# A change to a kernel

A Trainium2 kernel in Tile. Each change is traced through the code before it is run; then its result is given, and at the end why.

## The inputs

From the reference program:

~~~python
D_MODEL = 1024
BATCH = 1
SEQ = 512
DEPTH = 1
HEAD_DIM = 64
N_ATTN_HEADS = 8
ATTN_WIDTH = N_ATTN_HEADS * HEAD_DIM
N_SGU_GROUPS = 8
SGU_GROUP_DIM = 64
SGU_WIDTH = N_SGU_GROUPS * SGU_GROUP_DIM
MIX_WIDTH = ATTN_WIDTH + SGU_WIDTH
IN_WIDTH = 3 * ATTN_WIDTH + 2 * SGU_WIDTH
DILATION_PATTERNS = ((128, 1), (512, 4), (2048, 16))
SGU_CHUNK = 128
ROPE_THETA = 500000.0
ROT_DIM = HEAD_DIM // 4
N_GROUPS = 4
EXPERTS_PER_GROUP = 8
TOP_K = 2
EXPERT_FF = 256
LN_EPS = 1e-5
NEG_INF = -1e30
DEEPNORM_ALPHA = (2 * DEPTH) ** 0.25
DEEPNORM_BETA = (8 * DEPTH) ** -0.25
kernel_name = "hybrid_dilated_attn_sgu_hmoe_deepnorm"
~~~

The reference program's inputs, by name, type and shape:

~~~text
x: float32 [1, 512, 1024]
positions: int32 [1, 512]
w_in: float32 [1, 1024, 2560]
sgu_ln_g: float32 [1, 512]
sgu_ln_b: float32 [1, 512]
w_spatial: float32 [1, 8, 128, 128]
b_spatial: float32 [1, 8, 128]
w_out: float32 [1, 1024, 1024]
ln1_g: float32 [1, 1024]
ln1_b: float32 [1, 1024]
w_group: float32 [1, 1024, 4]
b_group: float32 [1, 4]
w_expert: float32 [1, 4, 1024, 8]
b_expert: float32 [1, 4, 8]
w_gate_up: float32 [1, 4, 8, 1024, 512]
w_down: float32 [1, 4, 8, 256, 1024]
ln2_g: float32 [1, 1024]
ln2_b: float32 [1, 1024]
~~~

## The kernel

This version passes the check below. Parts that the changes do not touch are left out, as marked.

~~~python
import math
from contextlib import ExitStack
import numpy as np
import concourse.bass as bass
import concourse.tile as tile
from concourse import mybir
from concourse.masks import make_identity
F32 = mybir.dt.float32
F32R = mybir.dt.float32r
BF16 = mybir.dt.bfloat16
I32 = mybir.dt.int32
U32 = mybir.dt.uint32
AF = mybir.ActivationFunctionType
ALU = mybir.AluOpType
AX = mybir.AxisListType
PSUM = bass.MemoryType.PSUM
DRAM = bass.MemoryType.DRAM
S = 512
D = 1024
H = 8
HD = 64
NT = 4
KD = 8
# ... lines 24 to 30 stand in the diff
THETA = 500000.0
ROT = 16
BIG = 1.0e30
def row_bc(ap, n, parts=128):
    return bass.AP(tensor=ap.tensor, offset=ap.offset, ap=[[0, parts], [1, n]])
def rsqrt_dve(nc, pool, y, var, n, name):
    v = pool.tile([128, n], F32, name=name + "_v")
    s = pool.tile([128, n], F32, name=name + "_s")
    nc.vector.tensor_scalar(v, var, EPS, None, op0=ALU.add)
    nc.vector.tensor_scalar(y.bitcast(I32), v.bitcast(I32), 1, None, op0=ALU.logical_shift_right)
    nc.vector.tensor_scalar(y.bitcast(I32), y.bitcast(I32), -1, 0x5F3759DF, op0=ALU.mult, op1=ALU.add)
    for _ in range(4):
        nc.vector.scalar_tensor_tensor(s, y, -0.5, y, op0=ALU.mult, op1=ALU.mult)
        nc.vector.tensor_tensor(s, s, v, op=ALU.mult)
        nc.vector.scalar_tensor_tensor(y, s, 1.5, y, op0=ALU.add, op1=ALU.mult)
def layer(tc, I, out):
    nc = tc.nc
    pe, dve, act, pool_e, sp = nc.tensor, nc.vector, nc.scalar, nc.gpsimd, nc.sync
    x_d = I["x"][0].rearrange("(i p) d -> p i d", p=128)
    win_d = I["w_in"][0].rearrange("(k p) n -> p k n", p=128)
    wout_d = I["w_out"][0].rearrange("(k p) n -> p k n", p=128)
    wgu_d = I["w_gate_up"][0].rearrange("g e (p k) f -> (g e) p (k f)", p=128)
    wd_d = I["w_down"][0].rearrange("g e (p c) d -> (g e) p (c d)", p=128)
    out_d = out[0].rearrange("(i p) d -> p i d", p=128)
    stacks, late_p = {}, []
    def open_pool(name, side="left", space=None):
        es = ExitStack()
        kw = dict(name=name, bufs=1, side=side)
        if space != DRAM:
            kw["reuse_waits"] = "tile"
        if space is not None:
# ... lines 62 to 66 left out
        stacks.pop(name).close()
    order = tc.manual_schedule(engines={mybir.EngineType.PE})
    order.__enter__()
    const = open_pool("const")
    dram = open_pool("hscr", space=DRAM)
    mixp = open_pool("mixp")
    seq = open_pool("seq")
    sgp = open_pool("sgp")
    pj = open_pool("pj", side="right")
    ps_pj = open_pool("ps_pj", space=PSUM)
    ps_tp = open_pool("ps_tp", space=PSUM)
    ps_sc = open_pool("ps_sc", space=PSUM)
    def ps_acc():
        return ps_pj.tile([128, 512], F32, name="acc", bufs=4)
    def ps_t():
        return ps_tp.tile([128, 4, 128], F32, name="tp", bufs=2)
    def ps_s():
        return ps_sc.tile([128, 512], F32, name="sc", bufs=2)
    def bc(t, shape):
        return t.to_broadcast(shape)
# ... lines 87 to 93 stand in the diff
    BLK = [0, 512, 2048, 1536, 1024]
    raws = {}
    last_w = [None]
    def load_w(b, k, n=2):
        raw = pj.tile([128, 2, 512], F32, name="w_raw", bufs=4)
        for z in range(0, 2, n):
            last_w[0] = sp.dma_start(out=raw[:, z:z + n], in_=win_d[:, k + z:k + z + n, BLK[b]:BLK[b] + 512])
        raws[b, k] = raw[:, 0]
        raws[b, k + 1] = raw[:, 1]
    def load_x(i, n):
        sp.dma_start(out=x_sb[:, i, n * 512:n * 512 + 512], in_=x_d[:, i, n * 512:n * 512 + 512])
    act.preload_act_table(AF.Sin)
    load_x(0, 0)
    load_w(0, 0, 1)
    load_x(1, 0)
    load_w(0, 2, 1)
    load_x(2, 0)
    load_x(3, 0)
    load_w(0, 4)
    load_w(0, 6)
    for i in range(NT):
        load_x(i, 1)
    make_identity(nc, ident)
    xTh = pj.tile([128, KD, S], F32R, name="xTh")
    xTl = pj.tile([128, KD, S], F32R, name="xTl")
    xtp = {}
    def x_transpose(i, kk):
        tp = xtp[i, kk] = ps_t()
        for j in range(4):
            k = kk * 4 + j
            pe.transpose(out=tp[:, j], in_=x_sb[:, i, k * 128:(k + 1) * 128], identity=ident)
    def x_split(i, kk):
        tp = xtp[i, kk]
        hi = xTh[:, kk * 4:kk * 4 + 4, i * 128:(i + 1) * 128]
        act.activation(hi, tp, AF.Copy)
        dve.tensor_tensor(xTl[:, kk * 4:kk * 4 + 4, i * 128:(i + 1) * 128], tp, hi.bitcast(F32), op=ALU.subtract)
# ... lines 130 to 132 left out
    def rope_tables():
        pos_i = sgp.tile([4, 128], I32, name="pos_i")
        pool_e.dma_start(out=pos_i, in_=I["positions"].rearrange("a (i p) -> (a i) p", p=128))
        pos_f = sgp.tile([4, 128], F32, name="pos_f")
        dve.tensor_copy(pos_f, pos_i)
        tp = ps_t()
        pe.transpose(out=tp[:, 0, 0:4], in_=pos_f, identity=ident[0:4, 0:4])
# ... lines 140 to 151 left out
        for sh in (9, 21, 33, 45):
            c = math.floor(rest * 2.0 ** sh) / 2.0 ** sh
            parts.append(c)
# ... lines 155 to 157 left out
        dve.tensor_scalar(nrd, nrd, MAG, None, op0=ALU.subtract)
        dve.tensor_scalar(nhi, nrd, MAG * 2048.0, None, op0=ALU.add)
        dve.tensor_scalar(nhi, nhi, MAG * 2048.0, None, op0=ALU.subtract)
        dve.tensor_tensor(nlo, nrd, nhi, op=ALU.subtract)
# ... lines 162 to 168 left out
        dve.tensor_scalar(nrd, nrd, MAG, None, op0=ALU.subtract)
# ... lines 170 to 183 left out
    abias = seq.tile([128, 4, 128], F32, name="abias")
    def attention_bias():
# ... lines 186 to 190 left out
        pool_e.iota(ddel, pattern=[[-1, 128]], base=256, channel_multiplier=1, allow_small_or_imprecise_dtypes=True)
        for mt, md in ((m4, 4.0), (m16, 16.0)):
            dve.tensor_scalar(itmp, ddel, 1.0 / md, None, op0=ALU.mult)
            dve.tensor_scalar(mt, itmp, MAG, None, op0=ALU.add)
            dve.tensor_scalar(mt, mt, MAG, None, op0=ALU.subtract)
# ... lines 196 to 198 left out
        pool_e.affine_select(out=b_d, in_=lt, pattern=[[-1, 128]], compare_op=ALU.is_ge, fill=-BIG, base=0, channel_multiplier=1)
        dve.tensor_scalar(b_f, m4, 1.0, BIG, op0=ALU.subtract, op1=ALU.mult)
# ... lines 201 to 203 left out
        pool_e.affine_select(out=upm, in_=upm, pattern=[[1, 128]], compare_op=ALU.is_ge, fill=0.0, base=0, channel_multiplier=-1)
# ... lines 205 to 208 left out
    sg_g = sgp.tile([128, 512], F32, name="sg_g")
    sg_b = sgp.tile([128, 512], F32, name="sg_b")
    wsT = sgp.tile([128, 8, 128], F32, name="wsT")
    bsp = sgp.tile([128, 8], F32, name="bsp")
    bsp8 = sgp.tile([8, 128], F32, name="bsp8")
    ws = sgp.tile([128, 8, 128], F32, name="ws")
    def sgu_consts():
        pool_e.dma_start(out=sg_g, in_=row_bc(I["sgu_ln_g"], 512))
        pool_e.dma_start(out=sg_b, in_=row_bc(I["sgu_ln_b"], 512))
        pool_e.dma_start(out=bsp8, in_=I["b_spatial"][0])
        pool_e.dma_start(out=ws, in_=I["w_spatial"][0].rearrange("g t s -> t g s"))
        pool_e.affine_select(out=ws, in_=ws, pattern=[[0, 8], [-1, 128]], compare_op=ALU.is_ge, fill=0.0, base=0, channel_multiplier=1)
    def ws_transpose(gg):
        tp = ps_t()
        for j in range(4):
            pe.transpose(out=tp[:, j], in_=ws[:, gg * 4 + j], identity=ident)
        act.activation(wsT[:, gg * 4:gg * 4 + 4], tp, AF.Copy)
    def bsp_transpose():
        tp = ps_t()
        pe.transpose(out=tp[:, 0, 0:8], in_=bsp8, identity=ident[0:8, 0:8])
# ... lines 229 to 235 stand in the diff
    u_sb = sgp.tile([128, NT, 512], F32, name="u_sb")
    fill = {}
    def at(b, k, f, *a):
        fill.setdefault((b, k), []).append((f, a))
    def proj_block(b, evac, first=None):
        acc = [ps_acc() for _ in range(NT)]
        ws_ = {}
        def w(k):
            if k not in ws_:
                if (b, k) not in raws:
                    load_w(b, k)
                raw = raws[b, k]
                wh = pj.tile([128, 512], F32R, name="w_hi", bufs=6)
                wl = pj.tile([128, 512], F32R, name="w_lo", bufs=6)
                act.activation(wh, raw, AF.Copy)
                dve.tensor_tensor(wl, raw, wh.bitcast(F32), op=ALU.subtract)
                ws_[k] = wh, wl
            return ws_[k]
        def mm(i, k):
# ... lines 255 to 257 left out
            pe.matmul(acc[i], xh, wh, start=(k == 0), stop=False)
            pe.matmul(acc[i], xh, wl, start=False, stop=False)
            pe.matmul(acc[i], xl, wh, start=False, stop=(k == KD - 1))
        if first:
            first(w, mm)
        for k in range(KD // 2 if first else 0, KD):
            for i in range(NT):
                mm(i, k)
            for f, a in fill.pop((b, k), []):
                f(*a)
        for i in range(NT):
            evac(i, acc[i])
    def q_parts(i, tp):
        for par in range(2):
            act.activation(qs[par][i][half[par]], tp[half[par]], AF.Copy)
        for par in range(2):
            dve.tensor_tensor(qs[par][i][half[1 - par]], tp[half[par]], qs[par][i][half[par]].bitcast(F32), op=ALU.subtract)
    def k_parts(i, tp):
        s_ = slice(i * 128, i * 128 + 128)
# ... lines 277 to 286 stand in the diff
            tf = t.rearrange("p h e -> p (h e)")
            (act.copy if i % 2 else dve.tensor_copy)(tf, acc)
            r = t[:, :, 0:ROT].rearrange("p h (z e) -> p h z e", z=2)
            a = pj.tile([128, H, 2, 8], F32, name="rope_a", bufs=2)
            b = pj.tile([128, H, 2, 8], F32, name="rope_b", bufs=2)
            pool_e.tensor_tensor(a, r, bc(cos2[:, i:i + 1], [128, H, 2, 8]), op=ALU.mult)
            for z in range(2):
                pool_e.tensor_tensor(b[:, :, z], r[:, :, 1 - z], bc(sin2[:, i:i + 1, z], [128, H, 8]), op=ALU.mult)
            pool_e.tensor_tensor(r, a, b, op=ALU.add)
            def tr():
                tp = ps_t()
                for j in range(4):
                    pe.transpose(out=tp[:, j], in_=tf[:, j * 128:(j + 1) * 128], identity=ident)
                parts(i, tp)
            at(nb, 3 + i, tr)
        return f
    mv = sgp.tile([128, NT, 2], F32, name="mv")
    def vs_evac(i, acc):
        act.activation(vs_sb[:, i], acc, AF.Gelu)
        st = sgp.tile([128, 6], F32, name="st", bufs=2)
        dve.bn_stats(st, vs_sb[:, i])
        dve.bn_aggr(mv[:, i], st)
    def sgu_norm():
        rs = sgp.tile([128, NT], F32, name="rs")
        var4 = sgp.tile([128, NT], F32, name="var4")
        dve.tensor_copy(var4, mv[:, :, 1])
        rsqrt_dve(nc, sgp, rs, var4, NT, "sgu")
        for i in range(NT):
            dve.scalar_tensor_tensor(vs_sb[:, i], vs_sb[:, i], mv[:, i, 0:1], sg_g, op0=ALU.subtract, op1=ALU.mult)
            dve.scalar_tensor_tensor(vs_sb[:, i], vs_sb[:, i], rs[:, i:i + 1], sg_b, op0=ALU.mult, op1=ALU.add)
    def sgu_z(gg):
        zp = ps_tp.tile([128, 2, NT, 64], F32, name="tp", bufs=2)
        for z in range(2):
            g = gg * 2 + z
            pe.matmul(zp[:, z], wsT[:, g], vs_sb[:, :, g * 64:(g + 1) * 64], start=True, stop=True)
        for z in range(2):
            g = gg * 2 + z
            us = u_sb[:, :, g * 64:(g + 1) * 64]
            dve.scalar_tensor_tensor(us, zp[:, z], bsp[:, g:g + 1], us, op0=ALU.add, op1=ALU.mult)
    def sgu_tr(i):
        tp = ps_t()
        for j in range(4):
            pe.transpose(out=tp[:, j], in_=u_sb[:, i, j * 128:(j + 1) * 128], identity=ident)
        hi = mT[i][:, 0, 4:8]
        act.activation(hi, tp, AF.Copy)
        dve.tensor_tensor(mT[i][:, 1, 4:8], tp, hi.bitcast(F32), op=ALU.subtract)
    PTs, outs = {}, {}
    def softmax(h, i, sc):
        hp, par = h // 2, h % 2
# ... lines 336 to 342 stand in the diff
                                 -0.125, 3.0e38, ALU.add, ALU.min, st4[:, 0:1])
        act.activation(P[:, 0:n], P[:, 0:n], AF.Exp, bias=st4[:, 0:1], scale=-1.0, accum_out=st4[:, 1:2])
        dve.reciprocal(st4[:, 2:3], st4[:, 1:2])
        pool_e.tensor_tensor(P[:, 0:n], P[:, 0:n], bc(st4[:, 2:3], [128, n]), op=ALU.mult)
        return P
    units = [(h, i) for hp in range(4) for i in (0, 2, 1, 3) for h in (2 * hp, 2 * hp + 1)]
    LOOK = 5
    EARLY = 5
    Ps = {}
    def start_unit(z):
        if z < len(units):
            Ps[z] = softmax(*units[z], ps_s())
    def first_half(w, mm):
        seg = tc.manual_schedule(engines={mybir.EngineType.DVE, mybir.EngineType.Activation})
        seg.__enter__()
        w(0)
        wt = ps_t()
        for z in range(6):
            pe.transpose(out=wt[:, z % 4], in_=ident, identity=ident)
        x_transpose(0, 0)
        for z in range(4):
            pe.transpose(out=wt[:, z % 4], in_=ident, identity=ident)
# ... lines 365 to 373 left out
                w(3)
                x_split(*nxt.pop(0))
            else:
                x_transpose(*nxt[0])
                mm(i, 1)
                x_split(*nxt.pop(0))
            mm(i, 2)
            if i > 0:
                x_transpose(*nxt[0])
            mm(i, 3)
            if i > 0:
                x_split(*nxt.pop(0))
                w(min(3 + i, 5))
        for f in (rope_tables, attention_bias):
            at(0, 4, f)
        at(0, 4, seg.__exit__, None, None, None)
    proj_block(0, rope_evac(q_parts, 1), first_half)
    proj_block(1, rope_evac(k_parts, 2))
    sgu_consts()
# ... lines 393 to 399 stand in the diff
    for gg in range(4):
        at(4, 3 + gg // 2, sgu_z, gg)
    at(4, 5, sgu_tr, 0)
    at(4, 6, sgu_tr, 1)
    act.preload_act_table(AF.Exp)
# ... lines 405 to 414 stand in the diff
    close_pool("sgp")
    NSLOT = 20
    slots = [None] * NSLOT
    wq = []
    def wslots(a, b, side):
        p = open_pool(f"w{a}", side=side)
        for z in range(a, b):
            slots[z] = lambda z=z: p.tile([128, 2048], F32, name=f"wc{z}")
        return p
    def wslots_in(p, z, tag):
        slots[z] = lambda: p.tile([128, 2048], F32, name=f"wc{z}", tag=tag)
    w0 = wslots(0, 6, "right")
    wo_raw = w0.tile([128, 4, 512], F32, name="wo_raw")
    wslots_in(w0, 11, "wo_raw")
    ln1_g = w0.tile([128, D], F32, name="ln1_g")
    for i, z in enumerate((12, 13, 15, 18)):
        wslots_in(mixp, z, f"mT{i}")
    def wfill(n):
        for src in srcs[len(wq):n]:
            t = slots[len(wq) % NSLOT]()
            if isinstance(t, list):
                for z in range(2):
                    sp.dma_start(out=t[z], in_=src[:, z * D:z * D + D])
            else:
                sp.dma_start(out=t, in_=src)
                t = [t[:, z * D:z * D + D] for z in range(2)]
            wq.append(t)
    srcs = []
    for p in range(NPAIR):
        gu = [wgu_d[2 * p + z][:, c * 2048:(c + 1) * 2048] for c in range(2) for z in range(2)]
        dn = [wd_d[2 * p + z] for z in range(2)]
        srcs += gu + dn
    opA = open_pool("opA", side="right")
    KORD = [4, 5, 6, 7, 0, 1, 2, 3]
# ... lines 449 to 452 left out
    def wo_load(n, k):
        sp.dma_start(out=wo_raw[:, k % 4], in_=wout_d[:, k, n * 512:n * 512 + 512])
    def wo_split(n, k):
        z = KORD.index(k)
        wh, wl = woh[n, k], wol[n, k] = wo[z // 2][:, z % 2 * 2], wo[z // 2][:, z % 2 * 2 + 1]
        act.activation(wh, wo_raw[:, k % 4], AF.Copy)
        e = dve if n or z in (2, 6) else pool_e
        e.tensor_tensor(wl, wo_raw[:, k % 4], wh.bitcast(F32), op=ALU.subtract)
# ... lines 461 to 470 left out
    wfill(6)
    def op_mm(acc, n, i, k):
        wh, wl = woh[n, k], wol[n, k]
        first, last = k == KORD[0], k == KORD[-1]
        mh, ml = mT[i][:, 0, k], mT[i][:, 1, k]
        pe.matmul(acc, mh, wh, start=first, stop=False)
        pe.matmul(acc, mh, wl, start=False, stop=False)
        pe.matmul(acc, ml, wh, start=False, stop=last)
# ... lines 479 to 481 left out
    def early_loads():
        sp.dma_start(out=wr[:, :, 0:4], in_=I["w_group"][0].rearrange("(k p) g -> p k g", p=128))
        for g in range(4):
            sp.dma_start(out=wr[:, :, 8 + 8 * g:16 + 8 * g], in_=I["w_expert"][0, g].rearrange("(k p) e -> p k e", p=128))
        sp.dma_start(out=ln1_g, in_=row_bc(I["ln1_g"], D))
    aw = open_pool("aw")
    late_p.append(aw)
    def pv_pair(hp):
        outs[hp] = ps_s() if hp == 2 else ps_acc()
        for j in range(NT):
            for par in range(2):
                h = 2 * hp + par
                a = 16 - 4 * j if par else 5 * j
                pe.matmul(outs[hp][half[par], j * 128:512], v_sb[:, j, h * 64:(h + 1) * 64],
                          PTs[hp][:, a:a + 4 - j].rearrange("p a b -> p (a b)"), start=(j == 0), stop=(j == NT - 1))
        o = outs[hp].rearrange("p (i s) -> p i s", i=NT)
        for i in range(NT):
            act.activation(mT[i][:, 0, hp], o[:, i], AF.Copy)
            dve.tensor_tensor(mT[i][:, 1, hp], o[:, i], mT[i][:, 0, hp].bitcast(F32), op=ALU.subtract)
    def finish_unit(z):
        h, i = units[z]
        hp, par = h // 2, h % 2
        if hp not in PTs:
            PTs[hp] = aw.tile([128, 20, 128], F32, name="PT", bufs=2)
        tp = ps_t()
        P = Ps.pop(z)
        for j in range(i + 1):
            pe.transpose(out=tp[:, i - j if par else j], in_=P[:, j * 128:(j + 1) * 128], identity=ident)
        a, d = (16 - 4 * i, 5) if par else (i, 4)
        (act.copy if z % 2 else dve.tensor_copy)(PTs[hp][:, a:a + d * i + 1:d], tp[:, 0:i + 1])
# ... lines 512 to 515 left out
    def op_first(i, kk):
        if i not in accs:
            accs[i] = ps_acc() if i < 2 else ps_s()
# ... lines 519 to 523 left out
    for z in range(len(units)):
        start_unit(z + LOOK)
        for _ in range(FZ.count(z)):
# ... lines 527 to 538 left out
    close_pool("seq")
    keep_p = open_pool("keep")
    w7 = wslots(6, 11, "left")
    ln1_b = w7.tile([128, D], F32, name="ln1_b")
    slots[19] = lambda: [p.tile([128, D], F32, name=f"wc19{n[-1]}", tag=n) for p, n in ((w0, "ln1_g"), (w7, "ln1_b"))]
# ... lines 544 to 555 left out
    sp.dma_start(out=gb8[:, 0], in_=I["ln1_g"][0].rearrange("(k p) -> k p", p=128))
    sp.dma_start(out=gb8[:, 1], in_=I["ln1_b"][0].rearrange("(k p) -> k p", p=128))
    pool_e.memset(lb, -BIG)
    pool_e.dma_start(out=lb[:, 0:4], in_=row_bc(I["b_group"], 4))
    pool_e.dma_start(out=lb[:, 8:40], in_=row_bc(I["b_expert"], 32))
    pool_e.dma_start(out=ln1_b, in_=row_bc(I["ln1_b"], D))
    def router_weights():
        tp = ps_t()
        for z in range(2):
            pe.transpose(out=tp[:, z, 0:8], in_=gb8[:, z], identity=ident[0:8, 0:8])
# ... lines 566 to 568 left out
    def router_sums():
        cp = ps_s()
# ... lines 571 to 575 left out
    def resid(i, n, acc):
        xs = x_sb[:, i, n * 512:(n + 1) * 512]
        dve.scalar_tensor_tensor(xs, xs, ALPHA, acc, op0=ALU.mult, op1=ALU.add)
        dve.bn_stats(st1[:, i, n], xs)
    def r_transpose(i, n):
        rTs[i, n] = op.tile([128, 4, 128], F32, name="rT", bufs=2)
        tp = ps_t()
        for j in range(4):
            k = n * 4 + j
            pe.transpose(out=tp[:, j], in_=x_sb[:, i, k * 128:(k + 1) * 128], identity=ident)
        act.copy(rTs[i, n], tp)
    def logit_mm(i, n):
        if n == 0:
            lps[i] = ps_s()
# ... lines 590 to 592 left out
    def ln1_stats(i):
        mv1 = op.tile([128, 6], F32, name="mv1", bufs=4)
        mv1s[i] = mv1
        dve.bn_aggr(mv1[:, 0:2], st1[:, i])
        act.activation(mv1[:, 2:3], mv1[:, 1:2], AF.Sqrt, bias=eps)
        dve.tensor_scalar(mv1[:, 4:5], mv1[:, 0:1], -1.0, None, op0=ALU.mult)
        dve.reciprocal(mv1[:, 3:4], mv1[:, 2:3])
        dve.tensor_tensor(mv1[:, 5:6], mv1[:, 4:5], mv1[:, 3:4], op=ALU.mult)
    def ln1_apply(i, cut):
        mv1 = mv1s[i]
        cs = [slice(a, b) for a, b in ((cut, 512), (max(cut, 512), D)) if a < b]
        for c in cs:
            xs = x_sb[:, i, c]
            act.activation(xs, xs, AF.Identity, bias=mv1[:, 5:6], scale=mv1[:, 3:4])
        for c in cs:
            xs = x_sb[:, i, c]
            pool_e.tensor_tensor(xs, xs, ln1_g[:, c], op=ALU.mult)
            pool_e.tensor_tensor(xs, xs, ln1_b[:, c], op=ALU.add)
    def ln1_rest(i, cut, part=None):
        mv1 = mv1s[i]
        xs = x_sb[:, i, 0:cut]
        if part in (None, 0):
            dve.scalar_tensor_tensor(xs, xs, mv1[:, 0:1], ln1_g[:, 0:cut], op0=ALU.subtract, op1=ALU.mult)
        if part in (None, 1):
            dve.scalar_tensor_tensor(xs, xs, mv1[:, 3:4], ln1_b[:, 0:cut], op0=ALU.mult, op1=ALU.add)
    def h_out(i):
        sp.dma_start(out=h_dram[i * 128:(i + 1) * 128, :], in_=x_sb[:, i])
# ... lines 620 to 625 left out
        pool_e.iota(t, pattern=pattern, base=base, channel_multiplier=cm, allow_small_or_imprecise_dtypes=True)
# ... lines 627 to 633 left out
    iota_p = iota("iota_p", [128, NPAIR], [[-2048, NPAIR]])
# ... lines 635 to 637 left out
    pool_e.affine_select(out=tri, in_=ones, pattern=[[1, 128]], compare_op=ALU.is_gt, fill=0.0, base=0, channel_multiplier=-1)
# ... lines 639 to 642 left out
    for z in range(2):
        pool_e.memset(vals[:, :, z, 6], float(S * z))
# ... lines 645 to 658 left out
    slot = small("slot", NT, 2)
    slotp = small("slotp", NPAIR, NT, 2, keep=True)
# ... lines 661 to 678 left out
    def route_rank(a, b):
        if not rks:
            rks[0] = ps_s()[:, 0:NT * NE].rearrange("p (i e) -> p i e", i=NT)
# ... lines 682 to 685 left out
    def route_gates(a, b):
        n = b - a
        dve.tensor_tensor(ex5[:, a:b, 0:4], lg[:, a:b, 0:4], bc(g8[:, a:b, 0:1], [128, n, 4]), op=ALU.subtract)
        dve.tensor_tensor(ex5[:, a:b, 4:5], e8[:, a:b, 1:2], e8[:, a:b, 0:1], op=ALU.subtract)
        act.activation(ex5[:, a:b], ex5[:, a:b], AF.Exp)
        dve.tensor_reduce(gsum[:, a:b], ex5[:, a:b, 0:4], axis=AX.X, op=ALU.add)
        dve.scalar_tensor_tensor(gsum[:, a:b], ex5[:, a:b, 4], 1.0, gsum[:, a:b], op0=ALU.add, op1=ALU.mult)
        dve.tensor_scalar(gsum[:, a:b], gsum[:, a:b], ALPHA, None, op0=ALU.mult)
        dve.reciprocal(gate[:, a:b, 0], gsum[:, a:b])
        dve.tensor_tensor(gate[:, a:b, 1], gate[:, a:b, 0], ex5[:, a:b, 4], op=ALU.mult)
        dve.tensor_copy(vals[:, a:b, :, 3], gate[:, a:b])
        dve.tensor_tensor(gres[:, a:b], gate[:, a:b], vals[:, a:b, :, 3], op=ALU.subtract)
        dve.tensor_copy(vals[:, a:b, :, 4], gres[:, a:b])
        dve.tensor_tensor(gres[:, a:b], gres[:, a:b], vals[:, a:b, :, 4], op=ALU.subtract)
        dve.tensor_copy(vals[:, a:b, :, 5], gres[:, a:b])
    def route_slots(i):
        dve.tensor_tensor(t2, A[:, i], bc(rks[0][:, i, None, :], [128, 2, NE]), op=ALU.mult)
        dve.tensor_reduce(slot[:, i], t2, axis=AX.X, op=ALU.add)
        dve.tensor_tensor(slotp[:, :, i], bc(slot[:, i, None, :], [128, NPAIR, 2]), bc(iota_p[:, :, None], [128, NPAIR, 2]),
                          op=ALU.add)
    def route_spill():
# ... lines 707 to 711 left out
        ct = ps_s()
        for i in range(NT):
            pe.matmul(ct[:, 0:NE], ones, Ab[:, i], start=(i == 0), stop=(i == NT - 1))
        cmax = small("cmax", 1)
        dve.tensor_reduce(cmax, ct[:, 0:NE], axis=AX.X, op=ALU.max)
        cmax_i = small("cmax_i", 1, dt=I32, keep=True)
        dve.tensor_copy(cmax_i, cmax)
        return cmax_i
    sels, tgs, tis, tos = {}, {}, {}, {}
    def pair_sel(p, a, b):
        if p >= NPAIR:
            return
        if p not in sels:
            sels[p] = (op.tile([128, 8, 128], BF16, name=f"sel{p}") if p < 3 else
                       keep_p.tile([128, 8, 128], BF16, name="sel", bufs=1))
        n = 2 * (b - a)
        dve.tensor_tensor(sels[p][:, 2 * a:2 * b], bc(iota_v.rearrange("p a b -> p (a b)")[:, None, :], [128, n, 128]),
                          bc(slotp[:, p, a:b].rearrange("p i z -> p (i z)")[:, :, None], [128, n, 128]), op=ALU.is_equal)
    def pair_list(p, ip, a, b):
# ... lines 731 to 737 stand in the diff
        tgs[p] = keep_p.tile([128, 2], F32, name="tg", bufs=6)
        tis[p] = keep_p.tile([128, 1], I32, name="ti", bufs=6)
        dve.tensor_reduce(tgs[p][:, 0:n], ip[:, 0:3 * n].rearrange("p (a b) -> p a b", a=n), axis=AX.X, op=ALU.add)
        if p <= 2:
            dve.tensor_scalar(tis[p], tgs[p][:, 0:1], float(1 << 20), float(S - 1), op0=ALU.add, op1=ALU.min)
        else:
            dve.tensor_scalar(tis[p], tgs[p][:, 0:1], float(1 << 20), None, op0=ALU.add)
    def gather(p):
        pool_e.indirect_dma_start(out=xgs[p % 2], out_offset=None, in_=h_dram[:, :],
                                  in_offset=bass.IndirectOffsetOnAxis(ap=tis[p][:, 0:1], axis=0),
                                  bounds_check=S - 1, oob_is_err=False)
    def gate_up(p, xT, k, gp):
        for z in range(2):
            zs = slice(64 * z, 64 * z + 64)
            w = wq[6 * p + 2 * (k // 4) + z]
            pe.matmul(gp[zs], xT[k // 4][:, k % 4, zs], w[k % 4 // 2][:, k % 2 * 512:k % 2 * 512 + 512],
                      start=(k == 0), stop=(k == KD - 1))
    S0 = []
    def slots_of(i):
# ... lines 757 to 761 left out
    def spread(acc, k, tiles, start=True, stop=True):
        for i in tiles:
            pe.matmul(acc[:, k % 4 * 128:k % 4 * 128 + 128], x_sb[:, i].rearrange("s (q k) -> s k q", k=KD)[:, k], S0[i],
                      start=(start and i == tiles[0]), stop=(stop and i == tiles[-1]))
    for kk, k in enumerate(KORD):
# ... lines 767 to 777 left out
        wfill({0: 7, 4: 8, 6: 9, 7: 10}.get(kk, 0))
# ... lines 779 to 782 left out
    wfill(11)
    for z, t in enumerate((wr, wrb)):
        dve.tensor_reduce(wsum[:, 40 * z:40 * z + 40], t.rearrange("p k a -> p a k"), axis=AX.X, op=ALU.add)
    wfill(12)
    L = NT - 1
    acc1 = {}
    def op_second(i, kk):
        if i not in acc1:
            acc1[i] = ps_acc()
# ... lines 792 to 794 left out
    for i in range(NT):
        for kk in range(KD):
            if i == L - 1 and kk == 4:
                for z in range(2):
                    op_second(L, z)
                wfill(15)
# ... lines 801 to 812 left out
            if i == L and kk == 3:
                wfill(17)
            if i == L and kk == 6:
                wfill(18)
# ... lines 817 to 832 left out
        if i < L:
            wfill((13, 14, 16)[i])
    xg12 = opA.tile([128, 2, D], F32, name="xg12", tag="wo3")
    xgs = [xg12[:, p] for p in range(2)]
    h_out(L - 1)
    wfill(19)
    r_transpose(L, 1)
    ln1_stats(L)
    xT0 = [op.tile([128, 4, 128], F32, name="rT", bufs=2) for _ in range(2)]
    x0f = [t.rearrange("p k s -> p (k s)") for t in xT0]
    parts = [ps_acc() for _ in range(4)]
# ... lines 844 to 868 left out
    ip0 = ps_t().rearrange("p a b -> p (a b)")
# ... lines 870 to 880 left out
    route_gates(0, NT)
    act.preload_act_table(AF.Silu)
    gp = ps_acc()
    for k in range(KD):
        gate_up(0, xT0, k, gp)
        if k == 0:
            pair_sel(3, 0, NT)
        if k == 5:
            cmax_i = route_spill()
        if k == 6:
            for p in range(3):
                pair_list(p, ips[p], 3, 7)
            for p in range(3):
                dve.tensor_reduce(tgs[p][:, 1:2], ips[p][:, 3:6], axis=AX.X, op=ALU.add)
                pair_out(p, ips[p])
    gspill = emask
    close_pool("op")
    close_pool("ep")
    mo = open_pool("mo")
# ... lines 900 to 906 stand in the diff
    def transposed(xg, xT, kk):
        xv = xg.rearrange("s (q k) -> s k q", k=KD)
        tp = ps_t()
        for j in range(4):
            pe.transpose(out=tp[:, j], in_=xv[:, kk * 4 + j], identity=ident)
        (act.copy if kk else dve.tensor_copy)(xT[:, kk], tp)
    def gated(gp, gates):
        sa = mo.tile([128, FF], F32, name="sa", bufs=1)
        act.activation(sa, gp[:, 0:FF], AF.Silu)
        dve.scalar_tensor_tensor(sa, sa, gates, gp[:, FF:], op0=ALU.mult, op1=ALU.mult)
        return sa
    def act_transposed(sa):
        av = sa.rearrange("s (q c) -> s c q", c=2)
        tp = ps_s().rearrange("p (c s) -> p c s", c=4)
        for c in range(2):
            pe.transpose(out=tp[:, c], in_=av[:, c], identity=ident)
# ... lines 923 to 961 stand in the diff
            pair_list(p, ip, 0, 7)
# ... lines 963 to 968 stand in the diff
    wfill(4 + NSLOT)
    sa = gated(gp, tgs[0][:, 1:2])
    fetch(3)
    for p in range(1, NPAIR):
        gp = ps_acc()
        left = []
        for k in range(KD):
            gate_up(p, [xTm[p % 2][:, kk] for kk in range(2)], k, gp)
# ... lines 977 to 988 stand in the diff
            if k == 5:
                fetch(p + 3)
            if k in (5, 6):
# ... lines 992 to 1081 stand in the diff
                sp.dma_start(out=t, in_=src.rearrange("a p f -> p (a f)"))
                return t
            og = [wload(c, wgu_d[bass.ds(e, 1), :, c * 2048:(c + 1) * 2048]) for c in range(2)]
            od = wload(2, wd_d[bass.ds(e, 1)])
            em = mo.tile([128, NE], F32, name="em")
            dve.tensor_scalar(em, iota_n, ctr, None, op0=ALU.is_equal)
            eg = mo.tile([128, NT, NE], F32, name="eg", tag="aT")
            dve.tensor_tensor(eg, gspill, bc(em[:, None, :], [128, NT, NE]), op=ALU.mult)
            og_t = mo.tile([128, NT], F32, name="og_t")
            dve.tensor_reduce(og_t, eg, axis=AX.X, op=ALU.add)
            dve.tensor_scalar(ctr, ctr, 1.0, None, op0=ALU.add)
            for i in range(NT):
                ho = xgs[i % 2]
                sp.dma_start(out=ho, in_=h_dram[i * 128:(i + 1) * 128, :])
                xT = [xTm[0][:, kk] for kk in range(2)]
                for kk in range(2):
                    transposed(ho, xTm[0], kk)
                gp = ps_acc()
                for k in range(KD):
                    pe.matmul(gp, xT[k // 4][:, k % 4], og[k // 4][:, (k % 4) * 512:(k % 4) * 512 + 512],
                              start=(k == 0), stop=(k == KD - 1))
                aT = act_transposed(gated(gp, og_t[:, i:i + 1]))
                dp = [ps_acc() for _ in range(2)]
                for n in range(2):
                    for c in range(2):
                        pe.matmul(dp[n], aT[:, c], od[:, c * 1024 + n * 512:c * 1024 + n * 512 + 512],
                                  start=(c == 0), stop=(c == 1))
                for n in range(2):
# ... lines 1110 to 1120 stand in the diff
        "w_group", "b_group", "w_expert", "b_expert", "w_gate_up", "w_down", "ln2_g", "ln2_b"]
def kernel(**inputs):
    import concourse.bacc as _bacc
    from concourse.bass_utils import run_bass_kernel_spmd as _run
    nc = _bacc.Bacc("TRN2", target_bir_lowering=False, num_devices=1, dynamic_dma_scratch_size=8192)
    arrays, I = {}, {}
    for name in _INS:
        a = np.ascontiguousarray(inputs[name])
        arrays[f"in_{name}"] = a
        I[name] = nc.dram_tensor(f"in_{name}", a.shape, mybir.dt.from_np(a.dtype), kind="ExternalInput").ap()
    o = nc.dram_tensor("out_h", (1, S, D), F32, kind="ExternalOutput").ap()
    with tile.TileContext(nc) as tc:
        layer(tc, I, o)
    r = _run(nc, [arrays], core_ids=[0])
    return r.results[0]["out_h"]
~~~

## The check

Each version is built for the chip and then run in the instruction-level simulator with its race detector on. The run must end, and the outputs must be finite and agree with the reference within bounds. A version can fail by a data race, a semaphore race, a deadlock, NaN or inf, wrong values, a read of memory that it has not written, or a refusal by the build. The simulator fills memory that was never written with NaN and refuses most reads of bytes that still belong to an earlier tile. Tile gives a tile its slot at its first write; tiles of one tag take their slots in the order in which the code first writes them, while other ready work may be reordered; a deadlock over slots is found when the kernel is built.

## Change 1, to the kernel above

~~~diff
--- before.py
+++ after.py
@@ -24,7 +24,7 @@
 NE = 32
 CAP = 64
 NPAIR = NE // 2
-NOUT = 12
+SUMMED = (0, 1, 2, NPAIR - 1)
 FF = 256
 ALPHA = 2.0 ** 0.25
 EPS = 1e-5
@@ -87,7 +87,7 @@
     h_dram = dram.tile([S, D], F32, name="h_dram")
     y_dram = dram.tile([2 * S, D], F32, name="y_dram")
     y_v = y_dram.rearrange("(z i p) d -> p i z d", p=128, z=2)
-    gz = const.tile([128, 2, S], F32R, name="gz")
+    zeros = const.tile([128, 256], F32, name="zeros")
     x_sb = const.tile([128, NT, D], F32, name="x_sb")
     ident = const.tile([128, 128], F32, name="ident")
     mT = [mixp.tile([128, 2, KD, 128], F32R, name=f"mT{i}") for i in range(NT)]
@@ -229,7 +229,7 @@
         dve.tensor_copy(bsp, tp[:, 0, 0:8])
     qs = [[mT[i][:, par, 0:4] for i in range(NT)] for par in range(2)]
     kh = seq.tile([128, 2, 4, S], F32R, name="kh")
-    kl = seq.tile([128, 4, S], F32R, name="kl")
+    kl = seq.tile([128, 2, 4, S], F32R, name="kl")
     half = [slice(0, 64), slice(64, 128)]
     v_sb = seq.tile([128, NT, 512], F32, name="v_sb")
     vs_sb = sgp.tile([128, NT, 512], F32, name="vs_sb")
@@ -277,10 +277,11 @@
         for par in range(2):
             act.activation(kh[half[par], par, :, s_], tp[half[par]], AF.Copy)
         for par in range(2):
-            o = kl[half[par], :, s_]
+            o = kl[half[par], par, :, s_]
             dve.tensor_tensor(o, tp[half[par]], kh[half[par], par, :, s_].bitcast(F32), op=ALU.subtract)
-        for par in range(2):
-            pool_e.tensor_copy(kh[half[1 - par], par, :, s_], kh[half[par], par, :, s_])
+        for t in (kh, kl):
+            for par in range(2):
+                pool_e.tensor_copy(t[half[1 - par], par, :, s_], t[half[par], par, :, s_])
     def rope_evac(parts, nb):
         def f(i, acc):
             t = pj.tile([128, H, HD], F32, name="qk_nat", bufs=4)
@@ -336,7 +337,7 @@
         n = 128 * (i + 1)
         q = qs[par][i][:, hp]
         pe.matmul(sc[:, 0:n], q, kh[:, par, hp, 0:n], start=True, stop=False)
-        pe.matmul(sc[:, 0:n], q[half[par]], kl[half[par], hp, 0:n], start=False, stop=True)
+        pe.matmul(sc[:, 0:n], q, kl[:, par, hp, 0:n], start=False, stop=True)
         st4 = seq.tile([128, 4], F32, name="st4", bufs=8)
         P = (seq if i < NT - 1 else late_p[0]).tile([128, n], F32, name=f"P{i}", bufs=2)
         dve.tensor_tensor_reduce(P[:, 0:n], sc[:, 0:n], abias.rearrange("p a b -> p (a b)")[:, 512 - n:512],
@@ -393,7 +394,7 @@
     at(3, 1, bsp_transpose)
     at(3, 2, ws_transpose, 0)
     at(3, 3, ws_transpose, 1)
-    pool_e.memset(gz.bitcast(F32), 0.0)
+    pool_e.memset(zeros, 0.0)
     proj_block(2, vs_evac)
     sgu_norm()
     proj_block(3, lambda i, acc: act.activation(u_sb[:, i], acc, AF.Gelu))
@@ -405,10 +406,10 @@
     for z in range(EARLY):
         at(4, (3, 3, 5, 7, 7)[z], start_unit, z)
     proj_block(4, lambda i, acc: (act.copy if i % 2 else dve.tensor_copy)(v_sb[:, i], acc))
-    zeros = gz.bitcast(F32).rearrange("p a b -> p (a b)")
     with tc.issue_after(last_w[0].ins):
         for i in range(NT):
-            sp.dma_start(out=y_v[:, i], in_=zeros[:, None, :].to_broadcast([128, 2, D]))
+            for z in range(2):
+                sp.dma_start(out=y_v[:, i, z].rearrange("p (a b) -> p a b", b=256), in_=zeros[:, None, :].to_broadcast([128, 4, 256]))
     sgu_tr(2)
     sgu_tr(3)
     close_pool("pj")
@@ -731,7 +732,7 @@
         for z in range(8):
             pe.matmul(ip[:, a:b], sels[p][:, z], vals[:, z // 2, z % 2, a:b], start=(z == 0), stop=(z == 7))
     def pair_out(p, ip):
-        if p < NOUT:
+        if p not in SUMMED:
             tos[p] = keep_p.tile([128, 1], I32, name="to", bufs=6)
             dve.scalar_tensor_tensor(tos[p], ip[:, 6:7], float(1 << 20), tgs[p][:, 0:1], op0=ALU.add, op1=ALU.add)
     def pair_tok(p, ip, n):
@@ -900,7 +901,7 @@
     wk = open_pool("wk")
     xTm = [wk.tile([128, 2, 4, 128], F32, name="xTm", bufs=2) for _ in range(2)]
     def one_hot(p):
-        G = gz[:, p % 2]
+        G = wk.tile([128, S], F32R, name="G", bufs=1)
         for i in range(NT):
             pool_e.tensor_scalar(G[:, i * 128:i * 128 + 128], iota_t, 128.0 * i, tgs[p][:, 0:1], op0=ALU.add, op1=ALU.is_equal)
         return G
@@ -923,39 +924,38 @@
         aT = mo.tile([128, 2, 128], F32, name="aT", bufs=1)
         act.copy(aT, tp[:, 0:2])
         return aT
-    def down(p, aT):
-        dp = [ps_acc() for _ in range(2)]
+    def down(p, aT, dp=None):
+        dp = dp or [ps_acc() for _ in range(2)]
+        last = p == NPAIR - 1
+        y = [wk.tile([128, D], F32R, name="y", bufs=2) for _ in range(2 if p in SUMMED else 1)]
         for n in range(2):
+            ns = slice(n * 512, n * 512 + 512)
             for c in range(2):
                 for z in range(2):
                     zs = slice(64 * z, 64 * z + 64)
                     w = wq[6 * p + 4 + z]
-                    pe.matmul(dp[n][zs], aT[:, c, zs], w[c][:, n * 512:n * 512 + 512],
-                              start=(c == 0), stop=(c == 1))
-        y = [wk.tile([128, D], F32R, name="y", bufs=2) for _ in range(1 if p < NOUT else 2)]
-        for n in range(2):
-            ns = slice(n * 512, n * 512 + 512)
-            if p < NOUT:
+                    pe.matmul(dp[n][zs], aT[:, c, zs], w[c][:, ns], start=(c == 0), stop=(c == 1))
+            if p not in SUMMED:
                 (dve.tensor_copy if n else act.copy)(y[0][:, ns].bitcast(F32), dp[n])
-            else:
+            elif not last:
                 act.activation(y[0][:, ns], dp[n], AF.Copy)
                 dve.tensor_tensor(y[1][:, ns], dp[n], y[0][:, ns].bitcast(F32), op=ALU.subtract)
-        if p < NOUT:
+            else:
+                act.activation(y[0][:, ns], dp[n], AF.Copy, accum_out=rs[:, 2 * n:2 * n + 1])
+                dve.scalar_tensor_tensor(y[1][:, ns], dp[n], 1.0, y[0][:, ns].bitcast(F32), op0=ALU.mult, op1=ALU.subtract,
+                                         accum_out=rs[:, 2 * n + 1:2 * n + 2])
+        if p not in SUMMED:
             pool_e.indirect_dma_start(out=y_dram[:, :], out_offset=bass.IndirectOffsetOnAxis(ap=tos[p][:, 0:1], axis=0),
                                       in_=y[0].bitcast(F32), in_offset=None, bounds_check=2 * S - 1, oob_is_err=False)
-        wfill(6 * p + 6 + NSLOT)
+        wfill(min(6 * p + 6 + NSLOT, len(srcs) - 2))
         return y
-    def combine(G, y, i, n, acc=None, wide=False):
-        cb = ps_acc() if wide or (acc is not None and i % 2 == 0) else ps_s()
+    def combine(G, y, i, n):
+        cb = ps_s()
         g = G[:, i * 128:(i + 1) * 128]
         ns = slice(n * 512, n * 512 + 512)
         pe.matmul(cb, g, y[0][:, ns], start=True, stop=False)
         pe.matmul(cb, g, y[1][:, ns], start=False, stop=True)
-        ys = x_sb[:, i, ns]
-        if acc is None:
-            dve.tensor_tensor(ys, ys, cb, op=ALU.add)
-        else:
-            dve.scalar_tensor_tensor(ys, ys, 1.0, cb, op0=ALU.mult, op1=ALU.add, accum_out=acc)
+        dve.tensor_tensor(x_sb[:, i, ns], x_sb[:, i, ns], cb, op=ALU.add)
     def fetch(p):
         if p < NPAIR:
             ip = ps_s()
@@ -963,6 +963,23 @@
             pair_tok(p, ip, 2)
             pair_out(p, ip)
             gather(p)
+    def read_back():
+        rb = []
+        for i in range(NT):
+            t = slots[(len(srcs) + i) % NSLOT]()
+            t = t if isinstance(t, list) else [t[:, z * D:z * D + D] for z in range(2)]
+            for z in range(2):
+                sp.dma_start(out=t[z], in_=y_v[:, i, z])
+            rb.append(t)
+        ts = []
+        for z in range(2):
+            t = slots[len(wq) % NSLOT]()
+            wq.append([t[:, c * D:c * D + D] for c in range(2)])
+            ts.append(t.rearrange("p (c n d) -> p n c d", c=2, n=2))
+        for n in range(2):
+            for z in range(2):
+                sp.dma_start(out=ts[z][:, n], in_=srcs[len(srcs) - 2 + z].rearrange("p (c n d) -> p n c d", c=2, n=2)[:, n])
+        return rb
     tiles = [(i, n) for i in range(NT) for n in range(2)]
     for kk in range(2):
         transposed(xgs[1], xTm[1], kk)
@@ -977,12 +994,12 @@
             if k == 0:
                 pair_sel(p + 3, 0, NT)
             if k == 1:
-                if p > NOUT:
+                if p - 1 in SUMMED:
                     G = one_hot(p - 1)
                 aT = act_transposed(sa)
             if k == 3:
                 y = down(p - 1, aT)
-                if p > NOUT:
+                if p - 1 in SUMMED:
                     left = list(tiles)
             if k in (4, 5) and p + 1 < NPAIR:
                 transposed(xgs[(p + 1) % 2], xTm[(p + 1) % 2], k - 4)
@@ -992,90 +1009,83 @@
                 for z in range(3):
                     if left:
                         combine(G, y, *left.pop(0))
-        wfill(6 * p + 4 + NSLOT)
+        wfill(min(6 * p + 4 + NSLOT, len(srcs) - 2))
         sa = gated(gp, tgs[p][:, 1:2])
         for t in left:
             combine(G, y, *t)
+    rb = read_back()
+    ln2 = slots[0]().rearrange("p (a d) -> p a d", a=2)
+    ln2_g, ln2_b = ln2[:, 0], ln2[:, 1]
+    sp.dma_start(out=ln2_g, in_=row_bc(I["ln2_g"], D))
+    sp.dma_start(out=ln2_b, in_=row_bc(I["ln2_b"], D))
     G = one_hot(NPAIR - 1)
     aT = act_transposed(sa)
-    rb = []
-    for i in range(NT):
-        t = slots[(6 * NPAIR + i) % NSLOT]()
-        t = t if isinstance(t, list) else [t[:, z * D:z * D + D] for z in range(2)]
-        for z in range(2):
-            sp.dma_start(out=t[z], in_=y_v[:, i, z])
-        rb.append(t)
-    def add_rows(i):
-        for z in range(2):
-            dve.tensor_tensor(x_sb[:, i], x_sb[:, i], rb[i][z], op=ALU.add)
-    add_rows(0)
-    add_rows(1)
-    for i in (2, 3):
-        pool_e.tensor_tensor(rb[i][0], rb[i][0], rb[i][1], op=ALU.add)
-    y = down(NPAIR - 1, aT)
-    for i in (2, 3):
-        dve.tensor_tensor(x_sb[:, i], x_sb[:, i], rb[i][0], op=ALU.add)
-    ln2 = slots[6]().rearrange("p (a d) -> p a d", a=2)
-    ln2_g, ln2_b = ln2[:, 0], ln2[:, 1]
-    pool_e.dma_start(out=ln2_g, in_=row_bc(I["ln2_g"], D))
-    pool_e.dma_start(out=ln2_b, in_=row_bc(I["ln2_b"], D))
-    o2 = [slots[z]().rearrange("p (a d) -> p a d", a=2) for z in (7, 8)]
+    o2 = [slots[z]().rearrange("p (a d) -> p a d", a=2) for z in (1, 2)]
     o_sb = [o2[i // 2][:, i % 2] for i in range(NT)]
+    sq = slots[3]().rearrange("p (a d) -> p a d", a=4)
     eps2 = mo.tile([128, 1], F32, name="eps2")
     pool_e.memset(eps2, EPS / ALPHA ** 2)
     act.preload_act_table(AF.Sqrt)
     st2 = mo.tile([128, NT, 8], F32, name="st2")
-    def ln2_stats(i):
+    rs = mo.tile([128, 4], F32, name="rs")
+    ra = mo.tile([128, NT], F32, name="ra")
+    nm = mo.tile([128, NT], F32, name="nm")
+    dp = [ps_acc() for _ in range(2)]
+    fin = {}
+    def fin_start(i, n):
+        if n == 0 or (i, n) not in fin:
+            fin[i, n] = (ps_acc, ps_s, ps_t, ps_acc)[i]()
+            if i == 2:
+                fin[i, n] = fin[i, n].rearrange("p a b -> p (a b)")
+        pe.matmul(fin[i, n], ident, x_sb[:, i, n * 512:n * 512 + 512], start=True, stop=False)
+    def fin_add(i, n):
+        for z in range(2):
+            pe.matmul(fin[i, n], G[:, i * 128:i * 128 + 128], y[z][:, n * 512:n * 512 + 512], start=False, stop=(z == 1))
+    for i in range(NT):
+        dve.tensor_tensor(x_sb[:, i], x_sb[:, i], rb[i][0], op=ALU.add)
+        dve.scalar_tensor_tensor(x_sb[:, i], x_sb[:, i], 1.0, rb[i][1], op0=ALU.mult, op1=ALU.add, accum_out=ra[:, i:i + 1])
+        if i < NT - 1:
+            for n in range(2):
+                fin_start(i, n)
+    dve.tensor_scalar(ra, ra, -1.0 / D, None, op0=ALU.mult)
+    y = down(NPAIR - 1, aT, dp)
+    for i in range(NT - 1):
+        fin_add(i, 0)
+    fin_start(NT - 1, 0)
+    mb = ps_acc()
+    fin[NT - 1, 1] = mb
+    for i in range(NT):
+        pe.matmul(mb[:, 4 * i:4 * i + 4], G[:, i * 128:i * 128 + 128].bitcast(F32), rs, start=True, stop=True)
+    dve.tensor_reduce(nm, mb[:, 0:4 * NT].rearrange("p (i a) -> p i a", a=4), axis=AX.X, op=ALU.add)
+    dve.scalar_tensor_tensor(nm, nm, -1.0 / D, ra, op0=ALU.mult, op1=ALU.add)
+    for i in range(NT - 1):
+        fin_add(i, 1)
+    fin_add(NT - 1, 0)
+    fin_start(NT - 1, 1)
+    fin_add(NT - 1, 1)
+    for i in range(NT):
         t = st2[:, i]
-        dve.tensor_scalar(t[:, 2:3], t[:, 0:1], t[:, 1:2], -1.0 / D, op0=ALU.add, op1=ALU.mult)
-        act.activation(o_sb[i], x_sb[:, i], AF.Square, bias=t[:, 2:3], accum_out=t[:, 3:4])
-        act.activation(t[:, 4:5], t[:, 3:4], AF.Sqrt, bias=eps2, scale=1.0 / D)
-    def ln2_rstd(i):
-        t = st2[:, i]
-        dve.reciprocal(t[:, 5:6], t[:, 4:5])
-        dve.tensor_tensor(t[:, 6:7], t[:, 2:3], t[:, 5:6], op=ALU.mult)
-    def ln2_high(i, cut):
-        t = st2[:, i]
-        o = o_sb[i][:, cut:]
-        act.activation(o, x_sb[:, i, cut:], AF.Identity, bias=t[:, 6:7], scale=t[:, 5:6])
-        pool_e.tensor_tensor(o, o, ln2_g[:, cut:], op=ALU.mult)
-        pool_e.tensor_tensor(o, o, ln2_b[:, cut:], op=ALU.add)
-    def ln2_low(i, cut):
-        t = st2[:, i]
-        for c in (slice(0, 512), slice(512, cut)) if cut > 512 else (slice(0, cut),):
-            o = o_sb[i][:, c]
-            dve.scalar_tensor_tensor(o, x_sb[:, i, c], t[:, 2:3], ln2_g[:, c], op0=ALU.add, op1=ALU.mult)
-            dve.scalar_tensor_tensor(o, o, t[:, 5:6], ln2_b[:, c], op0=ALU.mult, op1=ALU.add)
-            sp.dma_start(out=out_d[:, i, c], in_=o)
-    def ln2_out(i, a, b):
-        sp.dma_start(out=out_d[:, i, a:b], in_=o_sb[i][:, a:b])
-    cuts = [384, 512, 512, 832]
-    for i in range(NT):
         for n in range(2):
-            combine(G, y, i, n, acc=st2[:, i, n:n + 1])
-        if i > 1:
-            ln2_rstd(i - 2)
-            ln2_high(i - 2, cuts[i - 2])
-        ln2_stats(i)
-        if i == 2:
-            ln2_low(0, cuts[0])
-    ln2_low(1, cuts[1])
-    ln2_out(0, cuts[0], D)
-    ln2_rstd(2)
-    ln2_high(2, cuts[2])
-    ln2_rstd(3)
-    ln2_high(3, cuts[3])
-    ln2_low(2, cuts[2])
-    ln2_out(1, cuts[1], D)
-    ln2_low(3, cuts[3])
-    ln2_out(2, cuts[2], D)
-    ln2_out(3, cuts[3], D)
+            act.activation(sq[:, 2 * (i % 2) + n], fin[i, n], AF.Square, bias=nm[:, i:i + 1], accum_out=t[:, n:n + 1])
+        act.activation(t[:, 2:3], t[:, 0:1], AF.Identity, bias=eps2, scale=1.0 / D)
+        act.activation(t[:, 3:4], t[:, 1:2], AF.Sqrt, bias=t[:, 2:3], scale=1.0 / D)
+        hs = [slice(0, 512), slice(512, D)]
+        for n in range(2):
+            dve.scalar_tensor_tensor(o_sb[i][:, hs[n]], fin[i, n], nm[:, i:i + 1], ln2_g[:, hs[n]], op0=ALU.add, op1=ALU.mult)
+        dve.reciprocal(t[:, 4:5], t[:, 3:4])
+        for n in range(2):
+            o = o_sb[i][:, hs[n]]
+            dve.scalar_tensor_tensor(o, o, t[:, 4:5], ln2_b[:, hs[n]], op0=ALU.mult, op1=ALU.add)
+            sp.dma_start(out=out_d[:, i, hs[n]], in_=o)
     seg.__exit__(None, None, None)
     full = nc.values_load(cmax_i[0:1, 0:1], min_val=0, max_val=S)
     ctr = small("ctr", 1, keep=True)
     pool_e.memset(ctr, 0.0)
     order.__exit__(None, None, None)
     with tc.If(full > CAP):
+        for i in range(NT):
+            for n in range(2):
+                dve.tensor_copy(x_sb[:, i, n * 512:n * 512 + 512], fin[i, n])
         with tc.For_i(0, NE, 1) as e:
             def wload(z, src):
                 t = slots[z]()
@@ -1110,11 +1120,16 @@
                     ys = x_sb[:, i, n * 512:(n + 1) * 512]
                     dve.tensor_tensor(ys, ys, dp[n], op=ALU.add)
         for i in range(NT):
-            for n in range(2):
-                dve.tensor_reduce(st2[:, i, n:n + 1], x_sb[:, i, n * 512:n * 512 + 512], axis=AX.X, op=ALU.add)
-            ln2_stats(i)
-            ln2_rstd(i)
-            ln2_low(i, D)
+            t = st2[:, i]
+            o = o_sb[i]
+            dve.tensor_reduce(t[:, 0:1], x_sb[:, i], axis=AX.X, op=ALU.add)
+            dve.tensor_scalar(t[:, 2:3], t[:, 0:1], -1.0 / D, None, op0=ALU.mult)
+            act.activation(o, x_sb[:, i], AF.Square, bias=t[:, 2:3], accum_out=t[:, 3:4])
+            act.activation(t[:, 4:5], t[:, 3:4], AF.Sqrt, bias=eps2, scale=1.0 / D)
+            dve.reciprocal(t[:, 5:6], t[:, 4:5])
+            dve.scalar_tensor_tensor(o, x_sb[:, i], t[:, 2:3], ln2_g, op0=ALU.add, op1=ALU.mult)
+            dve.scalar_tensor_tensor(o, o, t[:, 5:6], ln2_b, op0=ALU.mult, op1=ALU.add)
+            sp.dma_start(out=out_d[:, i], in_=o)
     for n in list(stacks)[::-1]:
         close_pool(n)
 _INS = ["x", "positions", "w_in", "sgu_ln_g", "sgu_ln_b", "w_spatial", "b_spatial", "w_out", "ln1_g", "ln1_b",
~~~

### Trace

1. Hunks in order.
- `NOUT = 12` becomes `SUMMED = (0, 1, 2, 15)`.
- `gz` (8 × 512 B rows, 4 KiB) goes; `zeros` [128, 256] F32 comes.
- `kl` doubles to [128, 2, 4, 512], with both halves filled by GpSimd copies; the second score matmul uses all 128 partitions.
- `y_dram` is zeroed by eight DMAs from `zeros`.
- `pair_out`: `tos` only for pairs outside `SUMMED`.
- `G` becomes a `wk` tile, bufs=1.
- `down`: optional `dp`, evacuation per `n`, `rs` accumulators for pair 15, `wfill` capped at `len(srcs) - 2`.
- `combine` uses `ps_s` only.
- `read_back`: `rb` loads and the last two weight loads.
- The tail: `ln2`, `o2`, `sq` in slots 0 to 3; `fin` tiles in `acc`, `sc`, `tp`; `mb`; new LayerNorm.
- The `If` branch copies `fin` into `x_sb` first.

2. Scores. With `q` holding hi on `half[par]` and lo on the other half, the second matmul now adds qh·kl + ql·kl. The extra term is a true part of q·k. `kl[half[1 - par], par, :, s_]` is written by the new copy for each `i` before any `kl[:, par, hp, 0:n]` read, and Tile tracks that write. `seq` grows 8 KiB, `const` shrinks 3 KiB, `wk` grows 2 KiB; pool totals cannot be formed from the printed lines.

3. Zeroing. The source is [128, 4 (step 0), 256] and the destination [128, 4, 256] names each element once. `pool_e.memset(zeros, 0.0)` precedes it. The broadcast is on the source side only, which is allowed.

4. `G` with bufs=1. It is built at p = 1, 2, 3 (k == 1) for pairs 0, 1, 2. The eight `tiles` are consumed three at k = 5, three at k = 6 and two after `gated`, all inside the same p. The next `G` write follows them in code, so the slot frees. Every column block `i * 128` is written before `combine` reads it.

5. Weight slots. `len(srcs)` = 96 and the cap is 94. `read_back` takes slots (96 + i) % 20 = 16, 17, 18, 19, whose last holders are wq 76 to 79 (pair 12 down, pair 13 gate-up), all read inside the loop. The two late loads take slots 94 % 20 = 14 and 95 % 20 = 15, from `srcs[94]` and `srcs[95]`; `down(15)` reads `wq[94]`, `wq[95]`. The (c n d) view matches `w[c][:, ns]`. Slots 0 to 3 last held wq 80 to 83, read by pair 13, done before the tail. `rb` is read after the scatter of pair 14, issued at p = 15, k = 3.

6. `y` slots, bufs=2: summed pairs take two, others one, each read before the next pair's write. `rs` is a local of `layer` bound before `down(15)` runs, and all four columns are written by n = 0, 1.

7. PSUM `acc` tag, `bufs=4`. Tile calls in the tail: `dp[0]`, `dp[1]`, `fin[0,0]`, `fin[0,1]`, `fin[3,0]`, `mb`. First writes in order: `fin[0,0]`, `fin[0,1]` (loop, i = 0), `dp[0]`, `dp[1]` (in `down`), `fin[3,0]`, `mb`. The previous `gp` is released after `gated`. `dp[0]` and `dp[1]` are released after their evacuations in `down`, so `fin[3,0]` and `mb` get those two slots. At the end four `acc` tiles live: `fin[0,0]`, `fin[0,1]`, `fin[3,0]`, `mb`. `sc` (bufs=2) holds `fin[1,*]`; the `tp` of `act_transposed(sa)` is read by `act.copy(aT, ...)` first. `tp` (bufs=2) holds `fin[2,*]`. All eight banks are held, with no cycle in the main path.

8. The condition `if n == 0 or (i, n) not in fin`: for (3, 1), `fin` already holds `mb`, so `fin_start(3, 1)` rewrites `mb` with `start=True`. That write follows `dve.tensor_reduce(nm, mb[:, 0:16]...)` in code on the same tile, and Tile orders it. The four small matmuls into `mb` each have `start=True, stop=True` on disjoint columns; they clear bits, not data, and nothing accumulates. Each `fin` group owns a bank, so no other `start=True` clears its bits between `fin_start` and `fin_add`.

9. Values. `ra` = −mean of x + rb0 + rb1; `mb` gives Gᵀ·rs, the accumulated row sums of pair 15 per token; `nm` ≈ −mean of the total. The variance is t0/D + eps2, then sqrt(t1/D + that). `sq` halves are 512 wide, matching `fin`. The arithmetic agrees with the old `ln2_stats`. Mixing an F32 identity matmul with F32R matmuls in one group: the Trainium skill does not say.

10. The new reader in the branch. Under `with tc.If(full > CAP):` the first lines are `dve.tensor_copy(x_sb[:, i, ...], fin[i, n])` for all eight `fin`. So each `fin` tile has an accessor inside the conditional block. Does the tile get released inside the block? A tile's release depends on all its accessors, and these tiles are allocated and first written outside, while the `If` is scheduled as one discrete unit that cannot interleave with outside instructions. The release of an outside tile must happen on both paths, taken or not, so it belongs after the block.

11. Inside the same block, the `For_i` body calls `transposed(ho, xTm[0], kk)` → `ps_t()`, `gp = ps_acc()`, `act_transposed` → `ps_s()`, and `dp = [ps_acc() ...]`. By step 7, `tp` has 2 of 2 slots held by `fin[2,*]`, `sc` 2 of 2 by `fin[1,*]`, `acc` 4 of 4. The first `pe.transpose(out=tp[:, j], ...)` in the loop needs a `tp` slot whose holder is released only when the block, which contains that transpose, has ended. That is a cycle over slots.

12. Does the SBUF side contradict this? In the branch `wload` calls `slots[z]()` for z = 0, 1, 2. Slot 0 now holds `ln2` and slots 1, 2 hold `o2`, each with bufs=1 under names `wc0`, `wc1`, `wc2`. After the loop, still in the branch, the code reads `ln2_g`, `ln2_b` and writes `o_sb[i]`. So `wload(0, ...)` needs the slot of `wc0`, whose holder `ln2` is read after the loop, and that later read uses `x_sb`, which depends on matmuls reading `og[0]`. The old code used slots 6, 7, 8 and avoided this. This cycle does not rest on step 10: `ln2` cannot be released before its last read, and its last read needs the new tile. The same holds for `o2` against `og[1]` and `od`.

13. Weighing. The cycle of step 12 is certain on every schedule: a one-slot tag is asked for a new tile while the old holder has accessors that depend on it. It is present whether or not the branch is taken, since slots are assigned at build. The PSUM cycle of step 11 is possible as well. An SBUF overflow from `kl` cannot be summed. The forecast is a deadlock over slots reported by the build.

Verdict before the run: it deadlocks (chance of passing: 5 in 100).

### Result

The version deadlocked.

~~~text
DeadlockException: Deadlock detected!
Tile wc0_4088 (needed by I-4076, BassTileLoopBlock from kernel.py::1089) is waiting for a slot of tag 'wc0' (without tag= or offset=, a tile's tag is its name) of pool 'w0' (bufs=1); all of that tag's slots are held by wc0_3919.
If the tiles on a line above must be live at the same time, raise bufs= for their tag or give some of them another tag.
  line 1147, in kernel: with tile.TileContext(nc) as tc:
~~~

## Trying a fix

Step 12 found this fault. `wc0_3919` is `ln2`, in the only slot of tag `wc0`; `wc0_4088` is the tile of `wload(0, ...)`, needed by the loop block. `o2` blocks `wc1` and `wc2` likewise. The loop needs three slots whose holders end before it: 4, 5 and 6.

~~~diff
--- before.py
+++ after.py
@@ -1089,5 +1089,5 @@
         with tc.For_i(0, NE, 1) as e:
             def wload(z, src):
-                t = slots[z]()
+                t = slots[z + 4]()
                 sp.dma_start(out=t, in_=src.rearrange("a p f -> p (a f)"))
                 return t
~~~

Slots 4, 5 and 6 last held `wq[84]` to `wq[86]`, gate-up weights of pair 14 read inside the main loop; no tail tile uses them, and the space total stays. The first fault may hide the PSUM cycle of step 11: the eight `fin` banks have their last readers in the `If`. If their release waits for the end of that block, the loop still cannot get a bank. That leaves the outcome nearly even. Chance of passing: 55 in 100.

The patched version deadlocked.

~~~text
DeadlockException: Deadlock detected!
Tile tp_4102 (needed by I-4076, BassTileLoopBlock from kernel.py::1089) is waiting for a slot of tag 'tp' (without tag= or offset=, a tile's tag is its name) of pool 'ps_tp' (bufs=2); all of that tag's slots are held by tp_3958, tp_3960.
If the tiles on a line above must be live at the same time, raise bufs= for their tag or give some of them another tag.
  line 1147, in kernel: with tile.TileContext(nc) as tc:
~~~

### A second try, on top of the first

The run shows that the first fault is gone, and that a second one, which it hid, now shows: the PSUM cycle of step 11. `tp_4102` is the tile of `ps_t()` in `transposed(ho, xTm[0], kk)`, and the loop block needs it. Both slots of `tp` are held by `tp_3958` and `tp_3960`, which are `fin[2, 0]` and `fin[2, 1]`. Their last readers are the `dve.tensor_copy` lines that the change put inside `with tc.If(full > CAP):`, and an outside tile read there is evidently not released before the loop in it. `fin[1, 0]` and `fin[1, 1]` fill `sc`, and the other four fill `acc`, in the same way. A repair has to end all eight uses before the branch. More `bufs` cannot serve, since PSUM has eight banks and all are held. So the copies move in front of the `If`.

~~~diff
--- before.py
+++ after.py
@@ -1083,8 +1083,8 @@
     pool_e.memset(ctr, 0.0)
     order.__exit__(None, None, None)
+    for i in range(NT):
+        for n in range(2):
+            dve.tensor_copy(x_sb[:, i, n * 512:n * 512 + 512], fin[i, n])
     with tc.If(full > CAP):
-        for i in range(NT):
-            for n in range(2):
-                dve.tensor_copy(x_sb[:, i, n * 512:n * 512 + 512], fin[i, n])
         with tc.For_i(0, NE, 1) as e:
             def wload(z, src):
~~~

With the copies outside, every `fin` tile has its last reader before the `If`, so the loop finds `tp`, `sc` and `acc` free. The branch reads only `x_sb`, which then holds the same sums on either path. The copies add eight DVE instructions to the main path and no tile. The wait of `x_sb` for the identity matmuls is tracked. What remains is a third slot conflict or a fault of values in the tail, which no run has reached yet. Chance of passing: 83 in 100.

The patched version passed the check.

The run confirms that both slot cycles are gone; the first patch ran alone and still deadlocked, the second was never run without the first, and the patched version was not run on a chip. Nothing printed shows that the branch was taken. The patch cures both faults and gives up branch-only copies: eight now run on each path. "The branch reads only `x_sb`" is false: it also reads `h_dram`, `gspill` and `ln2_g`. "A repair has to end all eight uses before the branch" is too strong as a rule: it holds for the loop as written, but in general each tag needs only enough slots free for the loop's own tiles.

## Why change 1 failed

Two rules decide the case, both from the messages and the code. A one-slot tag takes no new tile until the holder's last reader is done, and for `ln2` and `o2` that reader comes after the loop and waits, through `x_sb`, on the loop's own weights. Before the change they sat in slots 6, 7 and 8, clear of `wload`'s 0, 1 and 2.

The second rule is for a tile written before the `If` and last read in it: as the second run bears out, its slot was not free for the loop inside that block, although the reads precede the loop in the code. Before the change no PSUM tile of the tail was read inside the `If`: `combine` added each bank into `x_sb` before it. The loop then had `tp`, `sc` and `acc` to itself.

On a chip. The build stops while the instructions are being ordered, so no program exists and nothing reaches a chip.

The trace in hindsight. Steps 12 and 11 decided it, and both hold. Step 10's reading of the release, reasoned and not printed, is consistent with the second run. Step 13 ranked the PSUM cycle as only possible, and it was real.

Step 1 is false in "`gz` (8 × 512 B rows, 4 KiB)": `gz` is [128, 2, 512], two rows of 2 KiB; the 4 KiB total stands. It is also false in "both halves filled by GpSimd copies": `dve.tensor_tensor(o, ...)` writes `kl[half[par], par, :, s_]`, and the GpSimd copy fills only the other half.

The patched version settles, for the build, the SBUF space for `kl` and, for the simulator, the mixed F32 and F32R group of step 9.

To carry over. When a change moves long-lived tiles to other tags or adds a reader in a branch, list every later request for those tags, those in unchanged branches and loops included. Where such a request finds no free slot, check that the last reader of at least one holder (for a loop, of enough holders for the loop's own tiles) comes before the new tile's first write, or does not wait on it, and, for a holder written before a block whose inner loop needs the slot, comes outside that block.
